# A change to a kernel

A Trainium2 kernel in raw Bass. Each change is traced through the code before it is run; then its result is given, and at the end why.

## The inputs

From the reference program:

~~~python
D_MODEL = 1024
BATCH = 1
SEQ = 512
DEPTH = 1
GRID_W = 64
CTX_LEN = 256
EPS = 1e-6
MLA_HEADS = 8
MLA_NOPE = 64
MLA_ROPE = 32
MLA_V_HEAD = 64
MLA_Q_LORA = 384
MLA_KV_LORA = 256
MLA_WIDTH = MLA_HEADS * MLA_V_HEAD
MLA_SCALE = (MLA_NOPE + MLA_ROPE) ** -0.5
ROPE_AXIS_DIM = MLA_ROPE // 2
ROPE_THETA = 10000.0
Q_BLOCK = 128
GLA_HEADS = 4
GLA_HEAD_K = 128
GLA_HEAD_V = 128
GLA_KEY = GLA_HEADS * GLA_HEAD_K
GLA_VALUE = GLA_HEADS * GLA_HEAD_V
GLA_QSCALE = GLA_HEAD_K ** -0.5
GATE_RANK = 16
GATE_NORM = 16.0
GLA_CHUNK = 64
D_FF = 2816
CONV_W = 3
IN_SPLITS = (MLA_Q_LORA, MLA_KV_LORA, MLA_ROPE, GLA_KEY, GLA_KEY, GLA_VALUE, GLA_VALUE, 2 * GATE_RANK, 2 * D_MODEL)
IN_COLS = sum(IN_SPLITS)
DEPTH_2 = 4
N_MIXERS = 3
N_A = (DEPTH_2 + 2) // 3
N_B = (DEPTH_2 + 1) // 3
N_C = DEPTH_2 // 3
D_RNN = 1280
A_HEADS = 16
A_HEAD_DIM = D_RNN // A_HEADS
A_CONV = 4
LRU_C = 8.0
D_SGU = D_MODEL
SGU_CHUNK = 128
SGU_GROUPS = 8
SGU_GROUP_DIM = D_SGU // SGU_GROUPS
C_CONV = 3
def setup_inputs(seed=0):
    out = dict(first_inputs(seed))
    for name, value in second_inputs(seed + 1).items():
        if name != "x":
            out[name + "_2"] = value
    return out
def setup_inputs(seed=0):
    import zlib
    import numpy as np
    out = dict(_drawn_inputs(seed))
    spreads = {}
    factors = {'b_ada': 2.752,
     'norm1_g': 3.047,
     'q_norm_g': 8.0,
     'kv_norm_g': 7.597,
     'gla_b_decay': 6.361,
     'gla_norm_g': 6.332,
     'conv_b': 39.556,
     'a_gate_a_b_2': 3.757,
     'norm2_g': 7.045}
    for name, (base, spread) in spreads.items():
        noise = np.random.default_rng([zlib.crc32(name.encode()), seed]).standard_normal(out[name].shape)
        drawn = base * np.exp(spread * noise) if base else spread * noise
        out[name] = jnp.asarray(drawn.astype(out[name].dtype))
    for name, factor in factors.items():
        out[name] = (out[name] * factor).astype(out[name].dtype)
    return out
~~~

## The kernel

This version passes the check below. Parts that the changes do not touch are left out, as marked.

~~~python
from contextlib import ExitStack
import numpy as np
import concourse.bass as bass
from concourse import mybir
F32 = mybir.dt.float32
F32R = mybir.dt.float32r
ALU = mybir.AluOpType
ACT = mybir.ActivationFunctionType
AX = mybir.AxisListType
P = 128
D = 1024
KT = D // P
T = 512
C = 256
TC = T + C
# ... lines 16 to 18 left out
SLOTS = 4
BANKS = 4
TP = 8
LAYERS = 4
RT = 1280 // P
# ... lines 24 to 30 left out
def own(gate, i):
    return ("own", (gate, i), None)
# ... lines 33 to 43 left out
for group in range(SG):
# ... lines 45 to 47 left out
QL, KVL = 384 // P, 256 // P
# ... lines 49 to 57 left out
FF1_GROUPS = [range(0, 8), range(8, 16), range(16, FF1)]
# ... lines 59 to 66 left out
OUT_AHEAD = OUT_Q + QL
AHEAD = [("q", 0), ("r", 0), ("r", 1)]
# ... lines 69 to 72 left out
OUT_KVNORM = OUT_QNORM + 1
GLA_STEPS = 2 * GH
def gla_outputs():
    at, n = {part: OUT_AHEAD + i for i, part in enumerate(AHEAD)}, OUT_KVNORM + 2
    for name, i, count in gla_order():
        at[name, i] = n
# ... lines 79 to 108 left out
    group, head, part = u // GROUP, u // 2 % 2, u % 2
# ... lines 110 to 112 left out
OUT_MERGE = OUT_ATT + 2 * UNITS
OUT_MIX = OUT_MERGE + 4 * KT
# ... lines 115 to 130 left out
def build(nc, io, names, upto=None, start_x=False):
    n_panels = io["weights"].shape[0]
    with ExitStack() as whole:
        def sem(name):
            return whole.enter_context(nc.semaphore(name))
        def sb(name, shape, dt=F32):
            return whole.enter_context(nc.sbuf_tensor(name, shape, dt))
        x = sb("x", [P, KT, T])
        h_hi = sb("h_hi", [P, KT, T], F32R)
        h_lo = sb("h_lo", [P, KT, T], F32R)
        w_raw = sb("w_raw", [P, SLOTS, TP * P])
        w_hi = sb("w_hi", [P, SLOTS, TP * P], F32R)
        w_lo = sb("w_lo", [P, SLOTS, TP * P], F32R)
        table = sb("table", [P, names["width"]])
        ones = sb("ones", [P, P])
        sgu_mask = sb("sgu_mask", [P, P])
        norms = sb("norms", [P, 5, T])
        square = norms[:, 0:2, :]
        square_sum, root, rstd = (norms[:, 2 + i, :] for i in range(3))
# ... lines 150 to 152 left out
        def col(name, i=0):
            return table[:, names[name] + i:names[name] + i + 1]
# ... lines 155 to 162 left out
                relu=([P, 4, T], F32), hidden=([P, 4, T], F32))
        overlay("sgu", sgu_v=([P, 4, D], F32), sgu_u=([P, KT, T], F32), sgu_w=([P, SG, P], F32),
                sgu_bias=([P, SG, P], F32), sgu_hi=([P, KT, T], F32R), sgu_lo=([P, KT, T], F32R),
                sgu_stat=([P, 4, 4], F32), sgu_sq=([P, D], F32), sgu_y=([P, 2, T], F32))
        overlay("conv", cnv_g=([P, 2, T], F32), cnv_x=([P, 2, T], F32), cnv_p=([P, 2, C_TAPS - 1 + T + 30], F32),
                cnv_c=([P, 2, T], F32), cnv_b=([P, 2, T], F32),
                cnv_hi=([P, KT, T], F32R), cnv_lo=([P, KT, T], F32R))
        M = memory
        acc = whole.enter_context(nc.psum_tensor("acc", [P, BANKS, T], F32))
        stat = whole.enter_context(nc.psum_tensor("stat", [P, T], F32))
# ... lines 173 to 178 stand in the diff
        out_taken = [sem(f"out_taken{b}") for b in range(BANKS)]
        const_in = sem("const_in")
        x_in = sem("x_in")
        squared = sem("squared")
        h_hi_made = sem("h_hi_made")
        summed = sem("summed")
        h_lo_made = sem("h_lo_made")
        stat_made = sem("stat_made")
        root_made = sem("root_made")
        rstd_made = sem("rstd_made")
# ... lines 189 to 237 left out
        first_out = {}
        n = 0
        if not start_x:
            n = FIRST_OUTS
        for layer in range(LAYERS):
            first_out["mix", layer] = n
            n += (A_OUTS, B_OUTS, C_OUTS)[layer % 3]
            first_out["mlp", layer] = n
            n += M_OUTS
# ... lines 247 to 252 stand in the diff
            return acc[:, o % BANKS, :]
        def scan_input(half, i):
            if half == 0:
                return M["rec_u"][:, i, :]
            return [side[:, 2, :], side[:, 1, :], side[:, 0, :], stat[:, :], M["rec_u"][:, 4, :]][i]
        def decay_square(i):
            return [side[:, 2, :], side[:, 1, :], side[:, 0, :], stat[:, :], M["rec_sq"][:, :]][i]
        def wait_made(eng, o, turn=None):
            eng.wait_ge(out_made, turn.value(o + 1) if turn else o + 1)
        def wait_taken(eng, o, turn=None):
            v = o // BANKS + 1
            eng.wait_ge(out_taken[o % BANKS], turn.value(v, turn.rate // BANKS) if turn else v)
# ... lines 265 to 270 left out
        def conv_bank(inst, m):
            return side[:, 2, :] if m % HALF == HALF - 1 else bank(rec_x_out(inst, m))
        def wait_conv_taken(eng, inst, m):
            if m % HALF == HALF - 1:
                eng.wait_ge(rec_last_taken, 2 * inst + m // HALF + 1)
            else:
                wait_taken(eng, rec_x_out(inst, m))
# ... lines 278 to 285 left out
        def wait_gate_made(eng, inst, half, part):
            if part in GATE_SIDE:
                eng.wait_ge(rec_side_made, len(GATE_SIDE) * (2 * inst + half) + GATE_SIDE.index(part) + 1)
            else:
                wait_made(eng, gate_out(inst, half, part))
        def wait_inner(eng, inst, half, i):
            if i < X_SIDE:
                eng.wait_ge(rec_inner, X_SIDE * (2 * inst + half) + i + 1)
            else:
                wait_taken(eng, gate_out(inst, half, ("x", i)))
        with ExitStack() as first:
            def fb(name, shape, dt=F32):
                return first.enter_context(nc.sbuf_tensor(name, shape, dt))
            mod = fb("mod", [P, 6 * KT, 2])
            gain1 = fb("gain1", [P, 2, KT])
            gain2 = fb("gain2", [P, 2 * KT])
# ... lines 302 to 309 left out
            with nc.sbuf_tensor("ada", [P, ADA_SLOTS, D], F32) as ada:
# ... lines 311 to 313 left out
            with ExitStack() as part:
                def fa(name, shape, dt=F32):
                    return part.enter_context(nc.sbuf_tensor(name, shape, dt))
                with ExitStack() as norm_part:
                    xc = norm_part.enter_context(nc.sbuf_tensor("xc", [P, KT, C], F32))
                    with nc.sbuf_tensor("ada_n", [P, 2, D], F32) as ada_n:
                        pass
                    norm_part.enter_context(nc.sbuf_tensor("ada_n_room", [P, 2, D], F32))
                    cvec = norm_part.enter_context(nc.sbuf_tensor("cvec", [P, D], F32))
                    norm_part.enter_context(nc.sbuf_tensor("mod_room", [P, D], F32))
                    mod_rows = norm_part.enter_context(nc.sbuf_tensor("mod_rows", [P, D], F32))
                    ada_more = norm_part.enter_context(nc.sbuf_tensor("ada_more", [P, ADA_FIRST - 2 - ADA_SLOTS, D], F32))
                with nc.sbuf_tensor("low_square", [P, QL * T + KVL * TC], F32) as low_square:
# ... lines 327 to 341 left out
                with nc.sbuf_tensor("zq_tail", [P, T], F32R) as zq_tail:
                    pass
                decay_w = fa("decay_w", [P, GH * P])
                with nc.sbuf_tensor("rope_q", [P, 2, T], F32) as rope_q:
# ... lines 346 to 351 left out
            with ExitStack() as part:
                om_hi = fa("om_hi", [P, 4, T], F32R)
                om_lo = fa("om_lo", [P, 4, T], F32R)
                with ExitStack() as att:
                    def ft(name, shape, dt=F32):
                        return att.enter_context(nc.sbuf_tensor(name, shape, dt))
# ... lines 358 to 360 left out
                    with nc.sbuf_tensor("kv_hi", [P, KVL, TC], F32R) as kv_hi:
# ... lines 362 to 364 left out
                with ExitStack() as att:
                    mg_hi = ft("mg_hi", [P, KT, T], F32R)
                    mg_lo = ft("mg_lo", [P, KT, T], F32R)
# ... lines 368 to 409 left out
        n_scaled_made = sem("n_scaled_made")
# ... lines 411 to 437 left out
        att_prob = sem("att_prob")
        att_turned = sem("att_turned")
        turned_taken = sem("turned_taken")
        att_o = sem("att_o")
        om_hi_made = sem("om_hi_made")
        om_lo_made = sem("om_lo_made")
        mg_made = sem("mg_made")
        mg_hi_made = sem("mg_hi_made")
        mg_lo_made = sem("mg_lo_made")
        ff_gelu = sem("ff_gelu")
# ... lines 448 to 453 stand in the diff
        own_root = sem("own_root")
        own_rstd = sem("own_rstd")
        def sums(norm):
            return C if norm == 1 else T
        spare_bank = [side[:, 1, :], side[:, 2, :]]
        ctx_squares = norms[:, 0:4, :].rearrange("p n (b c) -> p (n b) c", c=C)
        ada_rows = side[:, 0, :]
        ada_columns = side[:, 1, :].rearrange("p (b g r) -> p g b r", b=4, g=ADA_GROUPS)
        def squares(norm, k):
            return (square[:, k % 2, :], ctx_squares[:, k, :])[norm] if norm < PE_NORMS else spare_bank[k % 2]
# ... lines 464 to 467 left out
        def added_at(n):
            return (stat[:, :], side[:, 2, :])[n % 2][:, P * (n // 2):P * (n // 2) + P]
        queries = [qe[:, :], ada[:, ADA_SLOTS - 1, D - T:D]]
        def ada_free(m):
            return m - ADA_FIRST - ADA_SLOTS + 1
        def first_block_sp(sp, load_panel):
# ... lines 474 to 491 left out
            for n in range(SLOTS, 2 * SLOTS):
                sp.wait_ge(panel_made, n - SLOTS + 1)
                load_panel(sp, n % SLOTS, n)
            for i, m in enumerate(range(ADA_FIRST, 6 * KT)):
                load_ada(m)
                if i % 4 == 3:
                    n = 2 * SLOTS + i // 4
                    sp.wait_ge(panel_made, n - SLOTS + 1)
                    load_panel(sp, n % SLOTS, n)
        def first_block_pe(pe, turn, next_tile, mm, begin_out, project, tile, norm_sum, skip_to_panel):
            def both(parts_a, parts_b, wa, wb, ready=None):
                a, b = begin_out(), begin_out()
                n = len(parts_a)
                for k in range(n):
# ... lines 506 to 514 left out
                    if k == n - 1:
                        ia.then_inc(out_made, 1)
                    ib = mm(b[:, 0:wb], w_lo[:, slot, cols], bh, False, k == n - 1)
                ib.then_inc(out_made, 1)
            h_parts = [(h_hi[:, k, :], h_lo[:, k, :]) for k in range(KT)]
# ... lines 520 to 528 left out
            def first_two():
                a, b = begin_out(), begin_out()
                pe.wait_ge(panel_made, 1)
                for k in range(KT + SECOND_LAG):
                    if k < KT:
                        cols = slice(P * k, P * k + P)
                        pe.wait_ge(h_lo_made, k + 1)
# ... lines 536 to 538 left out
                        if k == KT - 1:
                            ins.then_inc(out_made, 1)
                    j = k - SECOND_LAG
                    if j == 0:
                        pe.wait_ge(panel_made, 2)
                    if j >= 0:
                        cols = slice(P * j, P * j + P)
                        ins = mm(b, w_hi[:, 1, cols], h_hi[:, j, :], j == 0, False)
                        if j == KT - 1:
                            ins.then_inc(panel_used, 1)
                        mm(b, w_hi[:, 1, cols], h_lo[:, j, :], False, False)
                        ins = mm(b, w_lo[:, 1, cols], h_hi[:, j, :], False, j == KT - 1)
                ins.then_inc(out_made, 1)
                tile[0] += 2 * TP
            pe.wait_ge(silu_made, 1)
            for j in range(KT):
                ada_block(j)
                if j == 1:
                    pe.wait_ge(summed, KT)
                    pe.matmul(stat[:, :], ones[:, :], square_sum[:, :], start=True, stop=True).then_inc(first_stat, 1)
# ... lines 559 to 564 left out
            pe.wait_ge(root_made, 1)
            for k in range(KT):
                pe.wait_ge(squared, KT + k + 1)
                pe.matmul(stat[:, 0:C], ones[:, :], ctx_squares[:, k, :], start=(k == 0), stop=(k == KT - 1)).then_inc(summed, 1)
            for _ in range(QL - 2 + len(AHEAD)):
                project(h_parts)
            pe.wait_ge(h_lo_made, 2 * KT)
# ... lines 572 to 574 left out
            outs = [begin_out() for _ in range(4)] + [side[:, 1, :], side[:, 2, :]]
            for k in range(KT):
# ... lines 577 to 580 left out
                for tb in range(KB):
                    hi, lo = (h_hi, h_lo) if tb < 4 else (hc_hi, hc_lo)
# ... lines 583 to 601 left out
            def gla_part(name, i):
# ... lines 603 to 633 left out
                if name == "added":
# ... lines 635 to 640 left out
                    pe.wait_ge(root_made, 2)
# ... lines 642 to 644 left out
                    ins.then_inc(out_made, 1)
# ... lines 646 to 650 left out
                if name == "sum":
# ... lines 652 to 655 left out
                    ins.then_inc(out_made, 1)
                if name == "spread":
                    pe.wait_ge(head_diag, i + 1)
                    out = begin_out()
                    pe.matmul(out[:, :], ones[:, :], square[:, i % 2, :], start=True, stop=True).then_inc(out_made, 1)
                if name == "keys":
                    pe.wait_ge(key_diag, 1)
                    for c0, c1 in ((0, T), (T, TC)):
                        out = begin_out()
                        pe.matmul(out[:, 0:c1 - c0], ones[:, :], key_spread[:, c0:c1], start=True, stop=True)\
                          .then_inc(out_made, 1)
# ... lines 667 to 702 left out
            for tb in range(KB):
# ... lines 704 to 710 left out
                ins.then_inc(out_made, 1)
            def scores(u):
                assert turn.out == out_scores(u)
                h, qb = unit_of(u)
                for c0, c1 in ((0, T), (T, TC)):
                    out = begin_out()
                    pe.matmul(out[:, 0:c1 - c0], q_t[0:QK, h, P * qb:P * qb + P], k_t[0:QK, h, c0:c1],
                              start=True, stop=True).then_inc(out_made, 1)
# ... lines 719 to 726 left out
            def values(group, blocks):
# ... lines 728 to 735 left out
                for b in blocks:
                    for head in range(2):
                        rows = slice(64 * head, 64 * head + 64)
                        h = 2 * pair + head
                        ins = pe.matmul(side[rows, pair % 2, C * half:C * half + C], v_mla[:, b, 64 * h:64 * h + 64],
# ... lines 741 to 743 left out
            assert turn.out == OUT_ATT
# ... lines 745 to 749 left out
            for u in range(UNITS):
# ... lines 751 to 754 left out
                if u == UNITS - 1:
                    project(h_parts)
                turn_probs(u)
            project(h_parts)
            values(UNITS // GROUP - 1, range(KB))
            assert turn.out == OUT_MERGE + 2
            for m in range(KT):
                if m:
                    project(h_parts)
                    project(h_parts)
                project([(om_hi[:, k, :], om_lo[:, k, :]) for k in range(4)],
# ... lines 766 to 779 stand in the diff
                    project([(ff_hi[:, group % 2, k, :], ff_lo[:, group % 2, k, :]) for k in range(n)],
                            (lambda k: pe.wait_ge(ff_lo_made, FF1_GROUPS[group][k] + 1)) if m == 0 else None)
            up(0)
            up(1)
            down(0)
            up(2)
            down(1)
            down(2)
            assert turn.out == FIRST_OUTS and tile[0] % TP == 0
        def first_block_act(act, feed):
            def load_exp_ln():
                act.add_instruction(mybir.InstLoadActFuncSet(name=nc.get_next_instruction_name(), engine=mybir.EngineType.Activation,
                                                             ins=[], outs=[], act_func_set_id=EXP_LN_SET))
# ... lines 793 to 805 left out
            def sq(k, norm, src):
                if norm != 1 and KT * norm + k >= 2:
                    act.wait_ge(summed, KT * norm + k - 1)
                w = sums(norm)
                act.activation(squares(norm, k), src[:, k, 0:w], ACT.Square).then_inc(squared, 1)
            def root_of(norm):
                if norm == 0:
                    act.wait_ge(first_stat, 1)
                elif norm == 1:
                    act.wait_ge(summed, 2 * KT)
                else:
                    act.wait_ge(stat_made, norm + 1 - PE_NORMS)
                if norm:
                    act.wait_ge(rstd_made, norm)
                w = sums(norm)
                act.activation(root[:, 0:w], stat[:, 0:w], ACT.Sqrt, bias=col("eps"), scale=1.0 / D).then_inc(root_made, 1)
            def modulated(n0, src, hi):
                for k in range(KT):
                    act.wait_ge(n_scaled_made, n0 + k + 1)
                    act.activation(hi[:, k, :], src[:, k, :], ACT.Copy).then_inc(h_hi_made, 1)
# ... lines 826 to 830 left out
            act.wait_ge(rstd_made, 1)
            for k in range(KT):
                act.wait_ge(n_scaled_made, k + 1)
                act.activation(h_hi[:, k, :], x[:, k, :], ACT.Copy).then_inc(h_hi_made, 1)
# ... lines 835 to 837 left out
            def take(o, out, func=ACT.Copy, width=T, **kw):
                wait_made(act, o)
                act.activation(out, bank(o)[:, 0:width], func, **kw).then_inc(out_taken[o % BANKS], 1)
            def take_root(o, out, n, count):
                wait_made(act, o)
                act.activation(out, bank(o)[:, 0:P * n:P], ACT.Sqrt, bias=col("eps"), scale=1.0 / count).then_inc(out_taken[o % BANKS], 1)
# ... lines 844 to 871 left out
            act.wait_ge(h_lo_made, 2 * KT)
# ... lines 873 to 879 left out
            for k in range(KVL):
                at = QL * T + TC * k
# ... lines 882 to 889 left out
            def gate_logs(u):
# ... lines 891 to 899 left out
                act.activation(ln[:, :], ln[:, :], ACT.Ln, bias=col("one")).then_inc(gla_ln, 1)
            def key_decays(u):
                act.wait_ge(gla_d, u + 1)
                act.activation(kd[:, :], kd[:, :], ACT.Exp, scale=1.0 / GATE_NORM).then_inc(gla_ed, 1)
            def sum_decays(u):
# ... lines 905 to 913 left out
                act.activation(ke[:, :], b_cum[:, 0:T], ACT.Exp, scale=-1.0 / GATE_NORM).then_inc(gla_e, 1)
            def head_square(h):
# ... lines 916 to 918 left out
                act.activation(square[:, h % 2, :], side[:, h % 2, :], ACT.Square).then_inc(gla_sq, 1)
# ... lines 920 to 941 left out
            for u in range(GLA_STEPS):
# ... lines 943 to 961 left out
                if u == GLA_STEPS - 3:
                    for k in range(QL):
                        act.activation(zq_hi[k], z_q[:, k, :], ACT.Copy, scale=col("q_norm", k)).then_inc(lr_hi, 1)
# ... lines 965 to 979 left out
            for pair in range(HEADS // 2):
# ... lines 981 to 985 left out
                act.activation(q_t[0:64, 2 * pair + 1, :], bank(o)[64:P, :], ACT.Copy).then_inc(out_taken[o % BANKS], 1)
            for pair in range(HEADS // 2):
# ... lines 988 to 990 left out
                act.activation(k_t[0:64, 2 * pair + 1, 0:T], bank(o)[64:P, :], ACT.Copy).then_inc(out_taken[o % BANKS], 1)
# ... lines 992 to 994 left out
            def exps(u):
# ... lines 996 to 999 left out
                for i, (c0, c1) in enumerate(((0, T), (T, TC))):
                    act.activation(prob[:, u % 2, c0:c1], bank(o + i)[:, 0:c1 - c0], ACT.Exp, scale=score_scale[:, 0, qb:qb + 1],
                                   bias=att_stat[:, u % 2, 1:2], accum_out=att_stat[:, u % 2, 2 + i:3 + i])\
                       .then_inc(out_taken[(o + i) % BANKS], 1)
            def pair_high(pair):
                act.wait_ge(att_o, pair + 1)
                act.activation(om_hi[:, pair, :], side[:, pair % 2, :], ACT.Copy).then_inc(om_hi_made, 1)
            exps(0)
            for u in range(UNITS):
# ... lines 1009 to 1014 left out
                cols = slice(P * (u % 2), P * (u % 2) + P)
                act.activation(low_blocks[:, :, cols], side[:, 2, :].rearrange("p (b q) -> p b q", b=4), ACT.Copy)
                act.activation(high_blocks[:, :, cols], stat[:, 0:2 * P].rearrange("p (b q) -> p b q", b=2),
# ... lines 1018 to 1020 left out
                act.dma_start(x[:, k, :], io["x"][:, k, :]).then_inc(x_in, 16)
            act.activation(rec_cl[:, 0, :], table[:, names["a_lambda"]:names["a_lambda"] + 2 * RT],
                           ACT.Exp, scale=-1.0).then_inc(rec_cl_exp, 1)
            act.wait_ge(rec_cl_exp, 1)
            act.activation(rec_cl[:, 1, :], rec_cl[:, 0, :], ACT.Ln, bias=col("one")).then_inc(rec_cl_ln, 1)
            for m in range(KT):
                o = OUT_MERGE + 4 * m
                if m >= 2:
                    act.wait_ge(mg_lo_made, m - 1)
                take(o, gate_m[:, m % 2, :], func=ACT.Sigmoid)
# ... lines 1031 to 1043 stand in the diff
                act.activation(ff_hi[:, group % 2, i, :], spare_bank[j % 2], ACT.Copy).then_inc(ff_hi_made, 1)
            def up(group):
                for i, j in enumerate(FF1_GROUPS[group]):
                    wait_taken(act, out_ff_up(group) + 2 * i)
                    act.activation(ff_conv[:, j % 2, :], ff_conv[:, j % 2, :], ACT.Gelu).then_inc(ff_gelu, 1)
                    if i:
                        high(group, i - 1)
                high(group, len(FF1_GROUPS[group]) - 1)
            for g in range(3):
                up(g)
            o = out_ff_down(2)
            for k in range(KT):
                wait_taken(act, o + k)
                act.wait_ge(summed, KT * NORM0 + k - 1)
                act.activation(spare_bank[k % 2], x[:, k, :], ACT.Square, scale=col("final1", k)).then_inc(squared, 1)
                if k:
                    act.wait_ge(own_summed, k)
                act.activation(side[:, 0, :], x[:, k, :], ACT.Square).then_inc(own_squared, 1)
# ... lines 1062 to 1064 left out
                act.activation(h_hi[:, k, :], x[:, k, :], ACT.Copy, scale=gain2[:, KT + k:KT + k + 1]).then_inc(h_hi_made, 1)
        last_of = [slice(CHUNK - 1, CHUNK), slice(0, 1)]
        def first_block_dve(dve, feed, feed_low):
# ... lines 1068 to 1072 left out
            def take(ins, o):
                ins.then_inc(out_taken[o % BANKS], 1)
                wait_taken(dve, o)
            def own(ins, s, count):
                ins.then_inc(s, 1)
                dve.wait_ge(s, count)
            def add_up(k, norm):
                w = sums(norm)
                dve.wait_ge(squared, KT * norm + k + 1)
                if k == 0:
                    if norm > PE_NORMS:
                        dve.wait_ge(stat_made, norm - PE_NORMS)
                    dve.tensor_copy(square_sum[:, 0:w], squares(norm, k)).then_inc(summed, 1)
                else:
                    dve.wait_ge(summed, KT * norm + k)
                    dve.tensor_tensor(square_sum[:, 0:w], squares(norm, k), square_sum[:, 0:w], ALU.add)\
                       .then_inc(summed, 1)
            def rstd_of(norm):
                w = sums(norm)
                dve.wait_ge(root_made, norm + 1)
                own(dve.reciprocal(rstd[:, 0:w] if norm < PE_NORMS else side[:, 0, :], root[:, 0:w]), rstd_made, norm + 1)
            def normed(norm, src, k):
                own(dve.tensor_tensor(src[:, k, :], src[:, k, :], rstd[:, 0:sums(norm)], ALU.mult), normed_made, KT * norm + k + 1)
            def modulated(n0, src, hi, lo, s):
                for k in range(KT + 1):
# ... lines 1098 to 1100 left out
                    if k:
                        dve.wait_ge(h_hi_made, n0 + k)
                        dve.tensor_tensor(lo[:, k - 1, :], src[:, k - 1, :], hi[:, k - 1, :].bitcast(F32),
                                          ALU.subtract).then_inc(h_lo_made, 1)
# ... lines 1105 to 1111 left out
            def gains(s):
                dve.wait_ge(ada_turned, 1)
                at = names["b_ada"]
# ... lines 1115 to 1132 left out
            dve.wait_ge(h_lo_made, 2 * KT)
# ... lines 1134 to 1157 left out
            dve.tensor_copy(v_tok[:, 4, :], side[:, 1, :]).then_inc(side_taken, 1)
            dve.tensor_copy(v_tok[:, 5, :], side[:, 2, :]).then_inc(side_taken, 1)
# ... lines 1160 to 1328 left out
            for m in range(KT):
# ... lines 1330 to 1334 left out
                wait_made(dve, o + 3)
                take(dve.tensor_tensor(gg, gg, bank(o + 3), ALU.mult), o + 3)
                own(dve.tensor_tensor(gm, gm, gg, ALU.add), mg_made, m + 1)
                dve.wait_ge(mg_hi_made, m + 1)
                own(dve.tensor_tensor(mg_lo[:, m, :], gm, mg_hi[:, m, :].bitcast(F32), ALU.subtract), mg_lo_made, m + 1)
            dve.wait_ge(rec_cl_ln, 1)
            for i, scale in ((0, -16.0), (2, 8.0), (3, -8.0)):
                dve.tensor_scalar(rec_cl[:, i, :], rec_cl[:, 1, :], scale, None, ALU.mult).then_inc(rec_cl_made, 1)
            dve.wait_ge(x_in, 32 + 16 * KT)
            def gated_add(o, k, gate):
# ... lines 1345 to 1366 stand in the diff
                src, conv = grid(bank(o)), grid(ff_conv[:, j % 2, :])
                wait_made(dve, o)
                link(dve.tensor_scalar(conv, src, col("conv_w", FF1 * 4 + j), col("conv_b", j), ALU.mult, ALU.add))
                around = [tap for tap in range(9) if tap != 4]
                for tap in around:
                    r, c = tap // 3 - 1, tap % 3 - 1
                    r0, r1, c0, c1 = max(0, -r), GRID_H - max(0, r), max(0, -c), GRID_W - max(0, c)
                    out = conv[:, r0:r1, c0:c1]
                    ins = dve.scalar_tensor_tensor(out=out, in0=src[:, r0 + r:r1 + r, c0 + c:c1 + c],
                                                   scalar=col("conv_w", FF1 * tap + j), in1=out, op0=ALU.mult, op1=ALU.add)
# ... lines 1377 to 1379 left out
            def gated(o, j):
                dve.wait_ge(ff_gelu, j + 1)
                wait_made(dve, o)
                take(dve.tensor_tensor(spare_bank[j % 2], bank(o), ff_conv[:, j % 2, :], ALU.mult), o)
            def hidden_low(group, i):
                j = FF1_GROUPS[group][i]
                dve.wait_ge(ff_hi_made, j + 1)
                own(dve.tensor_tensor(ff_lo[:, group % 2, i, :], spare_bank[j % 2], ff_hi[:, group % 2, i, :].bitcast(F32),
                                      ALU.subtract), ff_lo_made, j + 1)
            def up(group):
                first, n = out_ff_up(group), len(FF1_GROUPS[group])
                for i, j in enumerate(FF1_GROUPS[group]):
                    convolved(first + 2 * i, j)
# ... lines 1393 to 1399 left out
            def both_sums(k):
                scaled_sum, own_sum, own_square = square_sum[:, :], square[:, 0, :], side[:, 0, :]
                dve.wait_ge(squared, KT * NORM0 + k + 1)
                if k == 0:
                    dve.wait_ge(stat_made, NORM0 - PE_NORMS)
# ... lines 1405 to 1414 left out
                dve.wait_ge(h_hi_made, KT * NORM0 + k + 1)
                dve.scalar_tensor_tensor(out=h_lo[:, k, :], in0=x[:, k, :], scalar=gain2[:, KT + k:KT + k + 1],
                                         in1=h_hi[:, k, :].bitcast(F32), op0=ALU.mult, op1=ALU.subtract).then_inc(h_lo_made, 1)
# ... lines 1418 to 1429 left out
        def load_panel(eng, slot, panel):
            eng.dma_start(w_raw[:, slot, :], io["weights"][panel].rearrange("p t c -> p (t c)")).then_inc(raw_in[slot], 16)
        block = whole.enter_context(nc.Block())
        @block.sync
        def _(sp):
            sp.dma_start(table[:, :], io["table"]).then_inc(const_in, 16)
            sp.dma_start(ones[:, :], io["ones"]).then_inc(const_in, 16)
# ... lines 1437 to 1447 left out
            with sp.Fori(0, turns) as it:
                for slot in range(SLOTS):
                    sp.wait_ge(panel_made, it * SLOTS + (lead - SLOTS + slot + 1))
                    load_panel(sp, slot, it * SLOTS + (lead + slot))
            for n in range(lead + SLOTS * turns, n_panels):
                sp.wait_ge(panel_made, n - SLOTS + 1)
                load_panel(sp, n % SLOTS, n)
            for k in range(KT):
                sp.wait_ge(scaled, k + 1)
                sp.dma_start(io["out"][:, k, :], x[:, k, :]).then_inc(result_out, 16)
            sp.wait_ge(result_out, 16 * KT)
        @block.gpsimd
        def _(pool):
            half = TP * P // 2
            def high(slot):
                pool.tensor_scalar(w_hi[:, slot, 0:half], w_raw[:, slot, 0:half], 1.0, 1.0, ALU.mult, ALU.mult)
# ... lines 1464 to 1478 stand in the diff
            for n in range(SLOTS - 1):
                low_then_high(n, n + 1, 16, None)
            first = SLOTS - 1
            turns = (n_panels - 1 - first) // SLOTS
            with pool.Fori(0, turns) as it:
                for j in range(SLOTS):
                    low_then_high((first + j) % SLOTS, it * SLOTS + (first + j + 1), it * 16 + 32, it * SLOTS + (j + 1))
            for n in range(first + SLOTS * turns, n_panels):
                last = n == n_panels - 1
                low_then_high(n % SLOTS, n + 1, None if last else 16 * ((n + 1) // SLOTS + 1), None if last else n + 2 - SLOTS)
        @block.tensor
        def _(pe):
# ... lines 1491 to 1494 left out
            def next_tile():
                t = tile[0]
                tile[0] += 1
                slot = t // TP % SLOTS
                if t % TP == 0:
                    pe.wait_ge(panel_made, turn.value(t // TP + 1))
                    pending[0] = t >= TP
                return slot, slice(P * (t % TP), P * (t % TP) + P)
            def mm(out, lhs, rhs, start, stop, group=False):
                ins = pe.matmul(out, lhs, rhs, start=start, stop=stop, skip_group_check=group)
                if pending[0]:
                    ins.then_inc(panel_used, 1)
# ... lines 1507 to 1511 left out
            def begin_out():
                o = turn.out
                turn.out += 1
                if o >= BANKS:
                    v = o // BANKS
                    pe.wait_ge(out_taken[o % BANKS], turn.value(v, turn.rate // BANKS))
                return bank(o)
            def project(parts, ready=None):
                out = begin_out()
                for k, (hi, lo) in enumerate(parts):
                    slot, cols = next_tile()
                    if ready:
                        ready(k)
                    last = k == len(parts) - 1
                    mm(out, w_hi[:, slot, cols], hi, k == 0, False)
                    mm(out, w_hi[:, slot, cols], lo, False, False)
                    ins = mm(out, w_lo[:, slot, cols], hi, False, last)
                ins.then_inc(out_made, 1)
            h_parts = [(h_hi[:, k, :], h_lo[:, k, :]) for k in range(KT)]
            def down_in_two(parts, ready):
                outs = []
                for ks in (range(0, HALF), range(HALF, len(parts))):
                    for i in range(BANKS):
# ... lines 1535 to 1537 left out
                        for k in ks:
# ... lines 1539 to 1541 left out
                            hi, lo = parts[k]
# ... lines 1543 to 1546 left out
                        if last:
                            ins.then_inc(out_made, 1)
                for _ in range(BANKS, KT):
                    project(parts)
            def norm_sum(norm):
                pe.wait_ge(summed, KT * (norm + 1))
                if norm:
                    pe.wait_ge(root_made, norm)
                pe.matmul(stat[:, :], ones[:, :], square_sum[:, :], start=True, stop=True).then_inc(stat_made, 1)
            def ready_h(norm):
                return lambda k: pe.wait_ge(h_lo_made, KT * norm + k + 1 - H_SKIP)
            corners_added = [0]
            def recurrent(inst, norm):
# ... lines 1560 to 1570 left out
                def gate_products(half):
                    outs, left, corner = {}, {}, {}
                    def ended(ins, part):
                        left[part] -= 1
                        if left[part] == 0:
                            ins.then_inc(rec_side_made if part in GATE_SIDE else out_made, 1)
# ... lines 1577 to 1580 left out
                    pe.wait_ge(root_made, norm + 1)
# ... lines 1582 to 1585 left out
                    for kind, a, b in GATE_STEPS:
                        slot, cols = next_tile()
                        if kind == "own":
# ... lines 1589 to 1592 left out
                            hi, lo = rec[m]
# ... lines 1594 to 1626 left out
            def spatial(norm):
                for half in range(2):
                    outs = []
# ... lines 1630 to 1708 left out
        def _(act):
# ... lines 1710 to 1804 left out
            def spatial(layer, norm):
# ... lines 1806 to 1810 left out
                for half in range(2):
                    for tb in range(4):
                        wait_made(act, o)
                        act.activation(M["sgu_v"][:, tb, 512 * half:512 * half + 512], bank(o), ACT.Gelu_apprx_tanh,
                                       scale=M["sgu_stat"][:, 0, tb:tb + 1]).then_inc(out_taken[o % BANKS], 1)
# ... lines 1816 to 1823 left out
                act.activation(M["sgu_stat"][:, 2, :], M["sgu_stat"][:, 1, :], ACT.Sqrt, bias=col("eps"),
                               scale=1.0 / D).then_inc(sgu_root, 1)
# ... lines 1826 to 1881 left out
        def _(dve):
# ... lines 1883 to 1909 left out
            def recurrent(inst, layer, norm):
                o = first_out["mix", layer]
                norm_rstd(norm)
                first = RT * inst
# ... lines 1914 to 2121 left out
            def hidden(o, j, half, made, turn=None):
# ... lines 2123 to 2128 left out
                if turn is None:
                    hi, lo = M["hid_hi"][:, half, j, :], M["hid_lo"][:, half, j, :]
                else:
                    hi, lo = (M[n][:, half, bass.ds(turn.it * SLOTS + j, 1), :].rearrange("p a t -> p (a t)")
# ... lines 2133 to 2195 left out
    part = w[P * k0:P * (k0 + kt), c0:c0 + cols]
# ... lines 2197 to 2247 left out
        for group in range(UG + 1):
# ... lines 2249 to 2264 left out
def second_constants(g):
    w_s, bias = g["b_w_s_2"][0], g["b_s_bias_2"][0]
# ... lines 2267 to 2272 left out
def input_columns(w_in):
    sizes = {"q": 384, "kv": 256, "rope": ROPE, "gq": 512, "gk": 512, "gv": 512, "gr": 512, "glow": 32, "gates": 2 * D}
    out, at = {}, 0
# ... lines 2276 to 2293 left out
    out.append(packed(np.concatenate([panels_by_column(uq, 0, QL, m) for m in range(HEADS)])))
    ukv = g["w_ukv"][0].reshape(KVL * P, HEADS, 2, 64)
    uk, uv = (ukv[:, :, i].reshape(KVL * P, HEADS * 64) for i in range(2))
    out.append(packed(np.concatenate([panels_by_column(uk, 0, KVL, m) for m in range(HEADS // 2)])))
# ... lines 2298 to 2300 left out
        out.append(packed(np.concatenate([panels_by_column(g[n][0], 0, 4, m) for n in ("w_br_mla", "w_br_gla")])))
# ... lines 2302 to 2317 left out
        pair, group = m // ADA_GROUPS, m % ADA_GROUPS
        part = w[2 * P * pair:2 * P * (pair + 1), T * group:T * (group + 1)]
# ... lines 2320 to 2353 left out
    for name, part in columns.items():
# ... lines 2355 to 2368 left out
~~~

## The check

Each version is built for the chip and then run in the instruction-level simulator with its race detector on. The run must end, and the outputs must be finite and agree with the reference within bounds. A version can fail by a data race, a semaphore race, a deadlock, NaN or inf, wrong values, a read of memory that it has not written, or a refusal by the build. The simulator fills memory that was never written with NaN and refuses most reads of bytes that still belong to an earlier tile.

## Change 1, to the kernel above

~~~diff
--- before.py
+++ after.py
@@ -173,6 +173,7 @@
         side = whole.enter_context(nc.psum_tensor("side", [P, 3, T], F32))
         raw_in = [sem(f"raw_in{s}") for s in range(SLOTS)]
         hi_made = sem("hi_made")
+        slot_free = sem("slot_free")
         panel_made = sem("panel_made")
         panel_used = sem("panel_used")
         out_made = sem("out_made")
@@ -247,6 +248,16 @@
         last_norm = n
         CONSTS = 48
         NORM0 = 0 if start_x else FIRST_NORMS
+        EARLY, LATE = slice(0, T // 2), slice(T // 2, T)
+        SPLIT = KT - SLOTS
+        LATE_ADDED_AFTER = (3, 5, 7, 8)
+        def half_out(cols, k):
+            return OUT_MIX + SPLIT + (k - SPLIT) // 2 + (2 if cols == LATE else 0)
+        def wait_half_added(eng, cols, k):
+            if k % 2 == 1:
+                wait_taken(eng, half_out(cols, k))
+            else:
+                eng.wait_ge(early_added if cols == EARLY else late_added, (k - SPLIT) // 2 + 1)
         PE_NORMS = 0 if start_x else 2
         H_SKIP = 0
         def bank(o):
@@ -448,6 +459,16 @@
         ff_hi_made = sem("ff_hi_made")
         ff_lo_made = sem("ff_lo_made")
         x_normed = sem("x_normed")
+        early_added = sem("early_added")
+        late_added = sem("late_added")
+        early_squared = sem("early_squared")
+        early_summed = sem("early_summed")
+        early_stat = sem("early_stat")
+        early_root = sem("early_root")
+        early_rstd = sem("early_rstd")
+        early_scaled = sem("early_scaled")
+        early_hi = sem("early_hi")
+        early_lo = sem("early_lo")
         own_squared = sem("own_squared")
         own_summed = sem("own_summed")
         own_stat = sem("own_stat")
@@ -766,14 +787,59 @@
                         (lambda k: pe.wait_ge(om_lo_made, k + 1)) if m == 0 else None)
                 project([(og_hi[:, k, :], og_lo[:, k, :]) for k in range(4)],
                         (lambda k: pe.wait_ge(og_lo_made, k + 1)) if m == 0 else None)
-            for m in range(KT):
-                project([(mg_hi[:, k, :], mg_lo[:, k, :]) for k in range(KT)],
-                        (lambda k: pe.wait_ge(mg_lo_made, k + 1)) if m == 0 else None)
-            norm_sum(2)
+            def half_of_panel(first, i, cols, out, parts, ready=None):
+                if cols == EARLY:
+                    pe.wait_ge(panel_made, first + i + 1)
+                for k, (hi, lo) in enumerate(parts):
+                    slot, at = (first + i) % SLOTS, slice(P * k, P * k + P)
+                    if ready:
+                        ready(k)
+                    ins = pe.matmul(out, w_hi[:, slot, at], hi[:, cols], start=(k == 0), stop=False)
+                    if k == 0 and (cols == EARLY) == (i == 0):
+                        ins.then_inc(panel_used, 1)
+                    pe.matmul(out, w_hi[:, slot, at], lo[:, cols], start=False, stop=False)
+                    ins = pe.matmul(out, w_lo[:, slot, at], hi[:, cols], start=False, stop=(k == TP - 1))
+                return ins
+            def mix_in_halves(parts):
+                first = tile[0] // TP
+                for cols in (EARLY, LATE):
+                    for i in range(SLOTS):
+                        if i % 2 == 0:
+                            out = begin_out()
+                        ins = half_of_panel(first, i, cols, out[:, C * (i % 2):C * (i % 2) + C], parts)
+                        if i % 2 == 1:
+                            ins.then_inc(out_made, 1)
+                        if cols == LATE and i == 0:
+                            pe.wait_ge(early_summed, SLOTS)
+                            pe.wait_ge(root_made, 2)
+                            pe.matmul(stat[:, EARLY], ones[:, :], square_sum[:, EARLY], start=True, stop=True).then_inc(early_stat, 1)
+                tile[0] += SLOTS * TP
+            def up_in_halves(parts):
+                first, outs = tile[0] // TP, []
+                for cols in (EARLY, LATE):
+                    for i in range(SLOTS):
+                        if cols == EARLY:
+                            outs.append(begin_out())
+                            ready = (lambda k: pe.wait_ge(early_lo, k + 1)) if i == 0 else None
+                        else:
+                            ready = (lambda k: pe.wait_ge(h_lo_made, 2 * KT + k + 1)) if i == 0 else None
+                        ins = half_of_panel(first, i, cols, outs[i][:, cols], parts, ready)
+                        if cols == LATE:
+                            ins.then_inc(out_made, 1)
+                        elif i == 1:
+                            pe.wait_ge(summed, KT * 3)
+                            pe.wait_ge(early_root, 1)
+                            pe.matmul(stat[:, LATE], ones[:, :], square_sum[:, LATE], start=True, stop=True).then_inc(stat_made, 1)
+                tile[0] += SLOTS * TP
+            merged = [(mg_hi[:, k, :], mg_lo[:, k, :]) for k in range(KT)]
+            for m in range(SPLIT):
+                project(merged, (lambda k: pe.wait_ge(mg_lo_made, k + 1)) if m == 0 else None)
+            mix_in_halves(merged)
+            up_in_halves(h_parts)
             def up(group):
-                for j in FF1_GROUPS[group]:
-                    for part in range(2):
-                        project(h_parts, (lambda k: pe.wait_ge(h_lo_made, 2 * KT + k + 1)) if j == 0 and part == 0 else None)
+                for i in range(2 * FF1_GROUPS[group][0], 2 * FF1_GROUPS[group][-1] + 2):
+                    if i >= SLOTS:
+                        project(h_parts)
             def down(group):
                 n = len(FF1_GROUPS[group])
                 for m in range(KT):
@@ -1031,13 +1097,37 @@
                 take(o + 1, gate_g[:, m % 2, :], func=ACT.Sigmoid)
                 act.wait_ge(mg_made, m + 1)
                 act.activation(mg_hi[:, m, :], gate_m[:, m % 2, :], ACT.Copy).then_inc(mg_hi_made, 1)
-            for k in range(KT):
+            def late_square(k):
+                wait_half_added(act, LATE, k)
+                act.wait_ge(summed, 2 * KT + max(k - 1, SPLIT))
+                act.activation(square[:, k % 2, LATE], x[:, k, LATE], ACT.Square).then_inc(squared, 1)
+            def modulated_high(cols, k):
+                if cols == EARLY:
+                    act.wait_ge(early_scaled, k + 1)
+                else:
+                    act.wait_ge(n_scaled_made, 2 * KT + k + 1)
+                act.activation(h_hi[:, k, cols], spare_bank[k % 2][:, cols], ACT.Identity, bias=mod[:, 3 * KT + k, 0:1])\
+                   .then_inc(early_hi if cols == EARLY else h_hi_made, 1)
+            for k in range(SPLIT):
                 wait_taken(act, OUT_MIX + k)
                 sq(k, 2, x)
-            root_of(2)
+            for k in range(SPLIT, KT):
+                wait_half_added(act, EARLY, k)
+                act.wait_ge(summed, 2 * KT + min(k - 1, SPLIT))
+                if k >= SPLIT + 2:
+                    act.wait_ge(early_summed, k - SPLIT - 1)
+                act.activation(spare_bank[k % 2][:, EARLY], x[:, k, EARLY], ACT.Square).then_inc(early_squared, 1)
+            act.wait_ge(early_stat, 1)
+            act.activation(root[:, EARLY], stat[:, EARLY], ACT.Sqrt, bias=col("eps"), scale=1.0 / D).then_inc(early_root, 1)
             for k in range(KT):
-                act.wait_ge(n_scaled_made, 2 * KT + k + 1)
-                act.activation(h_hi[:, k, :], spare_bank[k % 2], ACT.Identity, bias=mod[:, 3 * KT + k, 0:1]).then_inc(h_hi_made, 1)
+                modulated_high(EARLY, k)
+                if k in LATE_ADDED_AFTER:
+                    late_square(SPLIT + LATE_ADDED_AFTER.index(k))
+            late_square(KT - 1)
+            act.wait_ge(stat_made, 3 - PE_NORMS)
+            act.activation(root[:, LATE], stat[:, LATE], ACT.Sqrt, bias=col("eps"), scale=1.0 / D).then_inc(root_made, 1)
+            for k in range(KT):
+                modulated_high(LATE, k)
             def high(group, i):
                 j = FF1_GROUPS[group][i]
                 wait_taken(act, out_ff_up(group) + 2 * i + 1)
@@ -1345,22 +1435,77 @@
                 wait_made(dve, o)
                 take(dve.scalar_tensor_tensor(out=x[:, k, :], in0=bank(o), scalar=mod[:, gate * KT + k, 0:1], in1=x[:, k, :],
                                               op0=ALU.mult, op1=ALU.add), o)
-            for k in range(KT + 1):
-                if k < KT:
+            def half_add(cols, k):
+                o = half_out(cols, k)
+                wait_made(dve, o)
+                ins = dve.scalar_tensor_tensor(out=x[:, k, cols], in0=bank(o)[:, C * (k % 2):C * (k % 2) + C],
+                                               scalar=mod[:, 2 * KT + k, 0:1], in1=x[:, k, cols], op0=ALU.mult, op1=ALU.add)
+                if k % 2 == 1:
+                    ins.then_inc(out_taken[o % BANKS], 1)
+                else:
+                    ins.then_inc(early_added if cols == EARLY else late_added, 1)
+            def half_sum(cols, k):
+                if cols == EARLY:
+                    dve.wait_ge(early_squared, k - SPLIT + 1)
+                    dve.wait_ge(summed, 2 * KT + SPLIT)
+                    if k > SPLIT:
+                        dve.wait_ge(early_summed, k - SPLIT)
+                else:
+                    dve.wait_ge(squared, 2 * KT + k + 1)
+                    dve.wait_ge(summed, 2 * KT + k)
+                term = spare_bank[k % 2][:, EARLY] if cols == EARLY else square[:, k % 2, LATE]
+                dve.tensor_tensor(square_sum[:, cols], term, square_sum[:, cols], ALU.add)\
+                   .then_inc(early_summed if cols == EARLY else summed, 1)
+            def half_rstd(cols):
+                if cols == EARLY:
+                    dve.wait_ge(early_root, 1)
+                    own(dve.reciprocal(side[:, 0, EARLY], root[:, EARLY]), early_rstd, 1)
+                else:
+                    dve.wait_ge(root_made, 3)
+                    own(dve.reciprocal(side[:, 0, LATE], root[:, LATE]), rstd_made, 3)
+            def half_scaled(cols, k):
+                if k >= 2 and cols == EARLY:
+                    dve.wait_ge(early_lo, k - 1)
+                if k >= 2 and cols == LATE:
+                    dve.wait_ge(h_lo_made, 2 * KT + k - 1)
+                dve.scalar_tensor_tensor(out=spare_bank[k % 2][:, cols], in0=x[:, k, cols], scalar=gain2[:, k:k + 1],
+                                         in1=side[:, 0, cols], op0=ALU.mult, op1=ALU.mult)\
+                   .then_inc(early_scaled if cols == EARLY else n_scaled_made, 1)
+            def half_low(cols, k):
+                if cols == EARLY:
+                    dve.wait_ge(early_hi, k + 1)
+                else:
+                    dve.wait_ge(h_hi_made, 2 * KT + k + 1)
+                dve.scalar_tensor_tensor(out=h_lo[:, k, cols], in0=spare_bank[k % 2][:, cols], scalar=mod[:, 3 * KT + k, 0:1],
+                                         in1=h_hi[:, k, cols].bitcast(F32), op0=ALU.add, op1=ALU.subtract)\
+                   .then_inc(early_lo if cols == EARLY else h_lo_made, 1)
+            for k in range(SPLIT + 1):
+                if k < SPLIT:
                     gated_add(OUT_MIX + k, k, 2)
                 if k:
                     add_up(k - 1, 2)
-            rstd_of(2)
+            for k in range(SPLIT, KT + 1):
+                if k < KT:
+                    half_add(EARLY, k)
+                if k > SPLIT:
+                    half_sum(EARLY, k - 1)
+            half_rstd(EARLY)
             for k in range(KT + 1):
                 if k < KT:
-                    if k >= 2:
-                        dve.wait_ge(h_lo_made, 2 * KT + k - 1)
-                    dve.scalar_tensor_tensor(out=spare_bank[k % 2], in0=x[:, k, :], scalar=gain2[:, k:k + 1], in1=side[:, 0, :],
-                                             op0=ALU.mult, op1=ALU.mult).then_inc(n_scaled_made, 1)
+                    half_scaled(EARLY, k)
                 if k:
-                    dve.wait_ge(h_hi_made, 2 * KT + k)
-                    dve.scalar_tensor_tensor(out=h_lo[:, k - 1, :], in0=spare_bank[(k - 1) % 2], scalar=mod[:, 3 * KT + k - 1, 0:1],
-                                             in1=h_hi[:, k - 1, :].bitcast(F32), op0=ALU.add, op1=ALU.subtract).then_inc(h_lo_made, 1)
+                    half_low(EARLY, k - 1)
+                if k in LATE_ADDED_AFTER:
+                    half_add(LATE, SPLIT + LATE_ADDED_AFTER.index(k))
+                if k - 1 in LATE_ADDED_AFTER:
+                    half_sum(LATE, SPLIT + LATE_ADDED_AFTER.index(k - 1))
+            half_sum(LATE, KT - 1)
+            half_rstd(LATE)
+            for k in range(KT + 1):
+                if k < KT:
+                    half_scaled(LATE, k)
+                if k:
+                    half_low(LATE, k - 1)
             def grid(ap):
                 return ap.rearrange("p (r c) -> p r c", r=GRID_H)
             def convolved(o, j):
@@ -1464,15 +1609,15 @@
                 pool.tensor_scalar(w_hi[:, slot, half:], w_raw[:, slot, half:], 1.0, 1.0, ALU.mult, ALU.mult).then_inc(hi_made, 1)
             def low_then_high(slot, made, landed, used):
                 after = (slot + 1) % SLOTS
-                if landed is not None:
-                    pool.wait_ge(raw_in[after], landed)
-                if used is not None:
-                    pool.wait_ge(panel_used, used)
                 pool.wait_ge(hi_made, made)
                 pool.tensor_tensor(w_lo[:, slot, 0:half], w_raw[:, slot, 0:half], w_hi[:, slot, 0:half].bitcast(F32), ALU.subtract)
                 pool.tensor_tensor(w_lo[:, slot, half:], w_raw[:, slot, half:], w_hi[:, slot, half:].bitcast(F32),
                                    ALU.subtract).then_inc(panel_made, 1)
                 if landed is not None:
+                    pool.wait_ge(raw_in[after], landed)
+                    if used is not None:
+                        pool.wait_ge(panel_used, used)
+                    pool.sem_inc(slot_free, 1)
                     high(after)
             pool.wait_ge(raw_in[0], 16)
             high(0)
~~~

### Trace

1. The hunks in order.
   - `slot_free` is a new semaphore.
   - Helpers: `EARLY` = columns 0:256, `LATE` = 256:512, `SPLIT` = 4, `half_out`, `wait_half_added`.
   - Ten early/late semaphores.
   - PE: `mix_in_halves` and `up_in_halves` replace four mix projections, `norm_sum(2)` and the first four up projections.
   - ACT: halved squares, roots and high parts of norm 2.
   - DVE: halved adds, sums, rstd, scaled and low parts.
   - Pool: `low_then_high` moves its two waits after the low part and adds `pool.sem_inc(slot_free, 1)`.

2. Output numbering. `half_out(EARLY,k)` for k=4..7 gives OUT_MIX+4, +4, +5, +5; LATE gives +6, +6, +7, +7. PE calls `begin_out` at i=0 and i=2 of each half, so +4..+7 in order, and the count stays KT. `out_made` rises at i=1 and i=3, once per output. `out_taken` rises on odd k only, once per output. Up takes outputs FF+0..3 in the EARLY pass and increments `out_made` four times in the LATE pass, in order. The group 0 loop runs i=0..15 with `i >= 4`, 12 projections. The total matches.

3. Panels and slots. `project` uses KT=8 tiles, one panel each. In `mix_in_halves`, `first = tile[0]//8`, and i=0..3 wait for `panel_made` first+1..first+4. Each of the four slots must be held until its own LATE half is done. What does `panel_used` mean? `next_tile` sets `pending` on the first tile of a panel with t >= TP, and `mm` then increments on that panel's first matmul: the increment on starting panel p says panel p-1 is finished, value p. The new code increments at k=0 when `(cols == EARLY) == (i == 0)`: EARLY i=0 (panel first-1 done), then LATE i=1,2,3 (first, first+1, first+2 done). The next increment, at up's EARLY i=0, says first+3 is done, since LATE i=3 has ended. Four per four panels, and matmuls complete in program order.

4. Does the Pool deadlock? PE needs panel first+3 made while `panel_used` stands at first. `low_then_high(n)` formerly waited `used` = n+2-SLOTS = n-2 before making panel n's low part. For n=first+3 that is first+1, which the EARLY pass never reaches. The new order makes the low part first, then waits. High of panel first+3 occurs in the call for n=first+2, with `used` = first, reached at EARLY i=0. So panel first+3 completes before the blocking wait, and the cycle opens.

5. Is overwriting safe? High of panel n+1 into its slot needs panel n-3 finished; `used` n-2 says n-3 is finished. `w_lo` of the next panel follows in the next call, behind the same wait on one queue. The SP wait `panel_made >= n-SLOTS+1` guards `w_raw`, and it needs low and high of panel n-4 to be done; `panel_made` follows the low part, after `hi_made`. The prefetch therefore still holds. The wait `hi_made >= made` comes before the low part reads `w_hi`.

6. Is the bare `pool.sem_inc(slot_free, 1)` a hazard? No printed line waits on `slot_free`, so its early firing gives no order to anything. It totals n_panels-1 or so. Its legality and whether a semaphore value limit exists are not shown; with several hundred panels the Trainium skill does not say, and `panel_made` climbs as far. Does `high(after)` now cross engine instructions without a wait? The two earlier calls touched a different slot, and the same Q7 cores own the same partitions.

7. Does reading `w_hi` or `h` in the up EARLY pass cover its panels? `panel_made` first+1.. needs `panel_used` increments of LATE mix, which precede. The increment at up's EARLY i=0 is a matmul, after `ready(0)` (`early_lo >= 1`). Panel first'+3 in slot 2 replaces mix's last panel and needs `panel_used` = first', given at that matmul. EARLY i=1..2 follow without a wait on it. No cycle.

8. PSUM banks and accumulation. Two mix halves share a bank: out[:,0:256] then out[:,256:512], each beginning with start=True on the same bank and quadrants. The second start clears bits of the first, but that group is already complete (sequential), so its data stays. In up, `outs[i][:, EARLY]` completes before LATE starts in the same bank. Fine. `stat[:, EARLY]` and `stat[:, LATE]` write one bank. Could PE write LATE while ACT reads EARLY? It waits `early_root >= 1`. Closed. Before the EARLY one, `root_made >= 2` covers norm 1's read; later readers of `stat` (attention `high_blocks`) are covered by PE's waits on `turned_taken`.

9. Does DVE read bank o while PE writes its other half? `half_add(EARLY,4)` waits `out_made` o+1, raised after i=1, so both halves are done. Bank reuse: LATE's OUT_MIX+6 needs `out_taken` for +2; up's FF+0 (= OUT_MIX+8) needs +4 taken, raised by k=5 after k=4 on the DVE queue. Reads of k=4 and k=5 are by one engine in order.

10. `spare_bank` and side conflicts. Bank side1 and side2: ACT writes EARLY squares at k%2 and DVE reads them. k=4: ACT writes side1; k=5: side2; k=6 side1 waits `early_summed >= 1`, which is the k=4 read. k=7 waits `>= 2`. `half_scaled(EARLY,0)` writes side1 after `half_rstd(EARLY)`, which waits `early_root`, behind `early_stat`, behind `early_summed >= 4`. Scaled k=2 waits `early_lo >= 1`, the low of k=0, itself behind `early_hi`. Scaled(k) on one bank and ACT's copy of k-1 on the other never meet. LATE: scaled(LATE,0) writes side1 after all EARLY lows; DVE order and `early_hi` 8 cover ACT. Its low of k=6 and 7 precede on the DVE queue, but is the completion of `half_low(EARLY,6)` before `half_scaled(LATE,0)` waited? It is a read of the EARLY columns, then a write to LATE columns, on one strict FIFO engine.

11. `side[:, 0, :]`: `half_rstd(LATE)` writes LATE columns while DVE's EARLY reads are earlier. `own` waits after.

12. Square buffers. `late_square(k)` for k=4..7 writes `square[:, k%2, LATE]` under `summed >= 16+max(k-1,4)`: 20, 20, 21, 22. At k=4, square[0] was last read by the add of k=2, `summed` 19; at k=5, square[1] by k=3, 20; k=6 needs k=4 summed, 21; k=7 needs 22. Matching. `half_sum(LATE,k)` waits `squared >= 16+k+1` and `summed >= 16+k`.

13. EARLY's own waits: ACT k=4 asks `summed >= 16+min(3,4)` = 19, k≥5 asks 20. Is side1 free for k=4? `sq(k,2,x)` now has norm=2, so it writes `squares(2,k)`: with `PE_NORMS` = 2, norm < 2 is false, so it returns `spare_bank[k % 2]` full width. Thus k=2 wrote side1, read by the add of k=2 (`summed` 19), and k=5's side2 needs 20. The counts fit exactly. Late squares go to SBUF `square`, so `norms` must be free there; head squares of GLA are long done.

14. Interleaving. ACT calls late_square after `modulated_high(EARLY,3)`, 5, 7 for k=4,5,6 and finally KT-1=7 (index 8 never occurs in range(8)). DVE: half_add(LATE) at k=3,5,7,8 for 4..7; half_sum at trips k=4,6,8 for 4,5,6, and 7 afterwards. Does anything cross? At trip 3 DVE runs scaled(3), low(2), add(LATE,4). Trip 4: scaled(4) waits `early_lo` 3; low(3) waits `early_hi` 4; half_sum(4) waits `squared` 21, ACT's late_square after high(3). ACT's `late_square(4)` waits `late_added` 1, already issued. At trip 5 DVE adds LATE 5 before ACT needs `out_taken`. Trip 8: low(7), add(LATE,7), half_sum(6). No cycle. The LATE adds wait for PE's LATE mix, which between i=0 and i=1 waits for `early_summed >= 4`, supplied before trip 0.

15. The `summed >= 24` wait in up's EARLY pass after i=1: DVE reaches 24 after early lows; PE EARLY i=0 needs `early_lo` 8, in trip 8. Consistent. Then `stat_made` reaches 1, ACT waits 3-2=1, `root_made` 3, `rstd_made` 3. `early_rstd` is waited only by DVE itself.

16. In-place `square_sum[:, LATE]` after full-width sums: EARLY sums run from `summed` 20; LATE k=4 waits 20. `x` halves: add(EARLY,k) before add(LATE,k) touch disjoint columns. ACT high with `bias=mod` as before. DVE `half_low(LATE)` reads PSUM plus SBUF `h_hi`, one PSUM tensor input; `half_scaled` reads x and side0, also one. `half_sum(EARLY)` likewise. `root` EARLY is written after `rstd_made` 2? The removed `root_of(2)` waited `rstd_made >= 2`; the new code does not, but ACT waited for normed work (`n_scaled_made` of norm 1, behind that reciprocal) in earlier lines, and `early_stat` follows DVE sums long after `own(..., rstd_made, 2)`, which DVE itself waits on.

17. h_hi EARLY is overwritten while `h_parts` of the merge projections could be read; scaled follows `out_made` of mix, after them in PE order. Later norms use `KT * NORM0` counts: `squared` and `h_lo_made` still gain eight each. `h_hi_made` and `n_scaled_made` too.

18. Every suspicion closed. The riskiest access is Pool's high part into a slot that PE rereads in its LATE pass; `pool.wait_ge(panel_used, used)` closes it, with increments at LATE i=1..3. The unseen `slot_free` legality leaves a small doubt. A pass is forecast.

Verdict before the run: it passes the check (chance of passing: 73 in 100).

### Result

The version passed the check.

## Why change 1 passed

A near version failed with a data race:

~~~text
PsumBankConflict: PSUM bank conflict (core 0): PE WRITE(acc) and the earlier DVE READ(acc) both use PSUM bank 0, partitions 0-31, and nothing orders them: the earlier instruction is DVE instruction #503 and engine PE is only synchronized with DVE instructions through #500.
[cut]
~~~

From that version to this one (the hunks that bear on the fault; 8 others are left out):

~~~diff
--- before.py
+++ after.py
@@ -250,4 +251,12 @@
         EARLY, LATE = slice(0, T // 2), slice(T // 2, T)
         SPLIT = KT - SLOTS
+        LATE_ADDED_AFTER = (3, 5, 7, 8)
+        def half_out(cols, k):
+            return OUT_MIX + SPLIT + (k - SPLIT) // 2 + (2 if cols == LATE else 0)
+        def wait_half_added(eng, cols, k):
+            if k % 2 == 1:
+                wait_taken(eng, half_out(cols, k))
+            else:
+                eng.wait_ge(early_added if cols == EARLY else late_added, (k - SPLIT) // 2 + 1)
         PE_NORMS = 0 if start_x else 2
         H_SKIP = 0
@@ -779,46 +788,53 @@
                 project([(og_hi[:, k, :], og_lo[:, k, :]) for k in range(4)],
                         (lambda k: pe.wait_ge(og_lo_made, k + 1)) if m == 0 else None)
-            def in_halves(parts, ready, between, early_made):
-                assert tile[0] % TP == 0 and len(parts) == TP
+            def half_of_panel(first, i, cols, out, parts, ready=None):
+                if cols == EARLY:
+                    pe.wait_ge(panel_made, first + i + 1)
+                for k, (hi, lo) in enumerate(parts):
+                    slot, at = (first + i) % SLOTS, slice(P * k, P * k + P)
+                    if ready:
+                        ready(k)
+                    ins = pe.matmul(out, w_hi[:, slot, at], hi[:, cols], start=(k == 0), stop=False)
+                    if k == 0 and (cols == EARLY) == (i == 0):
+                        ins.then_inc(panel_used, 1)
+                    pe.matmul(out, w_hi[:, slot, at], lo[:, cols], start=False, stop=False)
+                    ins = pe.matmul(out, w_lo[:, slot, at], hi[:, cols], start=False, stop=(k == TP - 1))
+                return ins
+            def mix_in_halves(parts):
                 first = tile[0] // TP
-                outs = []
+                for cols in (EARLY, LATE):
+                    for i in range(SLOTS):
+                        if i % 2 == 0:
+                            out = begin_out()
+                        ins = half_of_panel(first, i, cols, out[:, C * (i % 2):C * (i % 2) + C], parts)
+                        if i % 2 == 1:
+                            ins.then_inc(out_made, 1)
+                        if cols == LATE and i == 0:
+                            pe.wait_ge(early_summed, SLOTS)
+                            pe.wait_ge(root_made, 2)
+                            pe.matmul(stat[:, EARLY], ones[:, :], square_sum[:, EARLY], start=True, stop=True).then_inc(early_stat, 1)
+                tile[0] += SLOTS * TP
+            def up_in_halves(parts):
+                first, outs = tile[0] // TP, []
                 for cols in (EARLY, LATE):
                     for i in range(SLOTS):
                         if cols == EARLY:
-                            pe.wait_ge(panel_made, first + i + 1)
                             outs.append(begin_out())
-                        for k, (hi, lo) in enumerate(parts):
-                            slot, at = (first + i) % SLOTS, slice(P * k, P * k + P)
-                            if i == 0:
-                                ready(cols, k)
-                            out = outs[i][:, cols]
-                            ins = pe.matmul(out, w_hi[:, slot, at], hi[:, cols], start=(k == 0), stop=False)
-                            if k == 0 and (cols == EARLY) == (i == 0):
-                                ins.then_inc(panel_used, 1)
-                            pe.matmul(out, w_hi[:, slot, at], lo[:, cols], start=False, stop=False)
-                            ins = pe.matmul(out, w_lo[:, slot, at], hi[:, cols], start=False, stop=(k == TP - 1))
+                            ready = (lambda k: pe.wait_ge(early_lo, k + 1)) if i == 0 else None
+                        else:
+                            ready = (lambda k: pe.wait_ge(h_lo_made, 2 * KT + k + 1)) if i == 0 else None
+                        ins = half_of_panel(first, i, cols, outs[i][:, cols], parts, ready)
                         if cols == LATE:
                             ins.then_inc(out_made, 1)
-                        elif early_made is not None:
-                            ins.then_inc(early_made, 1)
-                        if i == 0:
-                            between(cols)
+                        elif i == 1:
+                            pe.wait_ge(summed, KT * 3)
+                            pe.wait_ge(early_root, 1)
+                            pe.matmul(stat[:, LATE], ones[:, :], square_sum[:, LATE], start=True, stop=True).then_inc(stat_made, 1)
                 tile[0] += SLOTS * TP
-            def early_sum(cols):
-                if cols == LATE:
-                    pe.wait_ge(early_summed, SLOTS)
-                    pe.wait_ge(root_made, 2)
-                    pe.matmul(stat[:, EARLY], ones[:, :], square_sum[:, EARLY], start=True, stop=True).then_inc(early_stat, 1)
-            def late_sum(cols):
-                if cols == EARLY:
-                    pe.wait_ge(summed, KT * 3)
-                    pe.wait_ge(early_root, 1)
-                    pe.matmul(stat[:, LATE], ones[:, :], square_sum[:, LATE], start=True, stop=True).then_inc(stat_made, 1)
             merged = [(mg_hi[:, k, :], mg_lo[:, k, :]) for k in range(KT)]
             for m in range(SPLIT):
                 project(merged, (lambda k: pe.wait_ge(mg_lo_made, k + 1)) if m == 0 else None)
-            in_halves(merged, lambda cols, k: None, early_sum, early_mixed)
-            in_halves(h_parts, lambda cols, k: pe.wait_ge(early_lo, k + 1) if cols == EARLY else pe.wait_ge(h_lo_made, 2 * KT + k + 1),
-                      late_sum, None)
+            mix_in_halves(merged)
+            up_in_halves(h_parts)
             def up(group):
                 for i in range(2 * FF1_GROUPS[group][0], 2 * FF1_GROUPS[group][-1] + 2):
@@ -1420,12 +1437,12 @@
                                               op0=ALU.mult, op1=ALU.add), o)
             def half_add(cols, k):
-                o = OUT_MIX + k
-                if cols == EARLY:
-                    dve.wait_ge(early_mixed, k - SPLIT + 1)
+                o = half_out(cols, k)
+                wait_made(dve, o)
+                ins = dve.scalar_tensor_tensor(out=x[:, k, cols], in0=bank(o)[:, C * (k % 2):C * (k % 2) + C],
+                                               scalar=mod[:, 2 * KT + k, 0:1], in1=x[:, k, cols], op0=ALU.mult, op1=ALU.add)
+                if k % 2 == 1:
+                    ins.then_inc(out_taken[o % BANKS], 1)
                 else:
-                    wait_made(dve, o)
-                dve.scalar_tensor_tensor(out=x[:, k, cols], in0=bank(o)[:, cols], scalar=mod[:, 2 * KT + k, 0:1], in1=x[:, k, cols],
-                                         op0=ALU.mult, op1=ALU.add)\
-                   .then_inc(early_added if cols == EARLY else out_taken[o % BANKS], 1)
+                    ins.then_inc(early_added if cols == EARLY else late_added, 1)
             def half_sum(cols, k):
                 if cols == EARLY:
~~~

The likeliest place to break was a PSUM bank used by PE and DVE together. Column halves do not separate them: the Trainium skill (PSUM) says two engines on one bank and quadrant collide even at disjoint columns.

In the near version each output kept one bank for both halves. `half_add` for EARLY read `bank(o)[:, cols]` as soon as `early_mixed` rose, while PE went on to write `outs[i][:, cols]` with the LATE columns of that bank, with no wait on that read. The wait `pe.wait_ge(early_summed, SLOTS)` came only after LATE i=0. The message names bank 0, a PE write and DVE read #503, with PE synchronised through #500; the pair is likely EARLY's first add (k=4) against LATE i=0.

Here two panels' halves of one pass share a bank: `half_out` gives +4, +4, +5, +5 for EARLY and +6, +6, +7, +7 for LATE. `ins.then_inc(out_made, 1)` comes only at odd i, and `half_add` starts with `wait_made(dve, o)`, so PE is done with the bank. LATE writes other banks, and `begin_out` waits until the output four earlier is taken; only odd k increments `out_taken`, after both reads in DVE's queue.

On a chip. No chip run of this version is shown, and a pass in the simulator leaves that open.

The trace in hindsight. Step 9 decided it: `out_made` after both halves, `out_taken` after the second read.

Step 12 is false: "square[0] was last read by the add of k=2" and "square[1] by k=3". For norm 2, `squares` returns `spare_bank[k % 2]`, as step 13 itself shows, so those adds read `side`. The counts 20, 20, 21, 22 stand, and `square` frees earlier.

Step 6's "several hundred panels" is a guess; its total of `n_panels`-1 increments recounts correctly. Steps 8, 13 and 16 lean on left-out lines for earlier users of `stat`, `square` and the norm 1 waits.

The pass settles, for the simulator, the doubt about `slot_free` being legal.

To carry over. When an output is split into column halves so that one engine can start early, check that the writer never returns to the same PSUM bank between the point where the reader may start and the reader's release, because disjoint columns of one bank and quadrant still collide.
